# A change to a kernel

A Trainium2 kernel in Tile. Each change is traced through the code before it is run; then its result is given, and at the end why.

## The inputs

From the reference program:

~~~python
D_MODEL = 1024
BATCH = 1
SEQ = 1024
DEPTH = 1
GRID_W = 64
WIN_H_MAX = 8
WIN_W = 16
ATTN_HEADS = 8
ATTN_HEAD_DIM = 64
ATTN_WIDTH = ATTN_HEADS * ATTN_HEAD_DIM
DN_HEADS = 4
DN_HEAD_DIM = 128
DN_WIDTH = DN_HEADS * DN_HEAD_DIM
DN_CONV = 5
DN_CHUNK = 64
D_MIX = ATTN_WIDTH + DN_WIDTH
IN_COLS = 3 * ATTN_WIDTH + 4 * DN_WIDTH + 4 * DN_HEADS
N_GROUPS = 8
EXPERTS_PER_GROUP = 8
N_EXPERTS = N_GROUPS * EXPERTS_PER_GROUP
TOP_K_IN_GROUP = 2
D_EXPERT = D_MODEL // 4
MOE_BLOCK = 256
EPS = 1e-6
kernel_name = 'hybrid_na_gdn_hmoe_block'
_drawn_inputs = setup_inputs
def setup_inputs(seed: int = 0) -> dict:
    key = jax.random.key(seed)
    ks = jax.random.split(key, 24)
    f32 = jnp.float32
    nrm = lambda k, shape, s: jax.random.normal(k, shape, f32) * s
    gain = lambda k, shape: 1.0 + 0.01 * jax.random.normal(k, shape, f32)
    L = DEPTH
    dt = jnp.exp(jax.random.uniform(ks[9], (L, 2, DN_HEADS), f32, np.log(1e-3), np.log(1e-1)))
    return {
        'x': nrm(ks[0], (BATCH, SEQ, D_MODEL), 1.0),
        'ln1_g': gain(ks[1], (L, D_MODEL)),
        'w_in': nrm(ks[2], (L, D_MODEL, IN_COLS), D_MODEL ** -0.5),
        'attn_q_norm_g': gain(ks[3], (L, ATTN_HEAD_DIM)),
        'attn_k_norm_g': gain(ks[4], (L, ATTN_HEAD_DIM)),
        'attn_rpb': nrm(ks[5], (L, ATTN_HEADS, 2 * WIN_H_MAX - 1, 2 * WIN_W - 1), 0.1),
        'attn_out_norm_g': gain(ks[6], (L, ATTN_WIDTH)),
        'dn_conv_w': nrm(ks[7], (L, DN_CONV, 3 * DN_WIDTH), DN_CONV ** -0.5),
        'dn_a_log': jnp.log(jax.random.uniform(ks[8], (L, 2, DN_HEADS), f32, 1.0, 16.0)),
        'dn_dt_bias': dt + jnp.log(-jnp.expm1(-dt)),
        'dn_out_norm_g': gain(ks[10], (L, DN_HEAD_DIM)),
        'w_out': nrm(ks[11], (L, D_MIX, D_MODEL), D_MIX ** -0.5),
        'ln2_g': gain(ks[12], (L, D_MODEL)),
        'router_group_w': nrm(ks[13], (L, D_MODEL, N_GROUPS), D_MODEL ** -0.5),
        'router_group_b': nrm(ks[14], (L, N_GROUPS), 0.01),
        'router_expert_w': nrm(ks[15], (L, D_MODEL, N_EXPERTS), D_MODEL ** -0.5),
        'router_expert_b': nrm(ks[16], (L, N_EXPERTS), 0.01),
        'expert_w_gate': nrm(ks[17], (L, N_EXPERTS, D_MODEL, D_EXPERT), D_MODEL ** -0.5),
        'expert_w_up': nrm(ks[18], (L, N_EXPERTS, D_MODEL, D_EXPERT), D_MODEL ** -0.5),
        'expert_w_down': nrm(ks[19], (L, N_EXPERTS, D_EXPERT, D_MODEL), D_EXPERT ** -0.5),
    }
def setup_inputs(seed=0):
    import zlib
    import numpy as np
    out = dict(_drawn_inputs(seed))
    spreads = {}
    factors = {'ln1_g': 3.419,
     'attn_q_norm_g': 5.32,
     'attn_k_norm_g': 5.974,
     'attn_out_norm_g': 5.575,
     'dn_out_norm_g': 6.419,
     'ln2_g': 4.292,
     'router_group_b': 5.399,
     'router_expert_b': 6.69}
    for name, (base, spread) in spreads.items():
        noise = np.random.default_rng([zlib.crc32(name.encode()), seed]).standard_normal(out[name].shape)
        drawn = base * np.exp(spread * noise) if base else spread * noise
        out[name] = __import__('jax').numpy.asarray(drawn.astype(out[name].dtype))
    for name, factor in factors.items():
        out[name] = (out[name] * factor).astype(out[name].dtype)
    return out
~~~

## The kernel

This version passes the check below. Parts that the changes do not touch are left out, as marked.

~~~python
from contextlib import ExitStack
import concourse.bass as bass
import concourse.tile as tile
from concourse import mybir
from concourse.masks import make_identity
from concourse._compat import with_exitstack
F32 = mybir.dt.float32
F32R = mybir.dt.float32r
I32 = mybir.dt.int32
U32 = mybir.dt.uint32
AF = mybir.ActivationFunctionType
OP = mybir.AluOpType
BF16 = mybir.dt.bfloat16
AX = mybir.AxisListType
PSUM = bass.MemoryType.PSUM
DRAM = bass.MemoryType.DRAM
P = 128
S = 1024
D = 1024
NT = S // P
NK = D // P
AH, AD = 8, 64
DH, DD = 4, 128
CH = 64
NCH = S // CH
EPS = 1e-6
NEG = -1.0e30
CAP = 64
OOB = 65536.0
MW = 12
KC0 = (0, 8, 24, 32)
@with_exitstack
def tile_layer(ctx, tc, a, out, dbg=None):
    nc = tc.nc
    pe, act, dve, pool, sp = nc.tensor, nc.scalar, nc.vector, nc.gpsimd, nc.sync
    def dump(name, t):
        if dbg and name in dbg:
            sp.dma_start(dbg[name], t)
    cst = ctx.enter_context(tc.tile_pool(name="cst", bufs=1))
    dram = ctx.enter_context(tc.tile_pool(name="scr", bufs=1, space=DRAM))
    ident = cst.tile([P, P], F32, name="ident")
    make_identity(nc, ident)
    mhalf = cst.tile([P, 32], F32, name="mhalf")
    pool.memset(mhalf, -0.5)
    def rsqrt(dst, src):
        n = src.shape[1]
        pool.tensor_tensor(dst, src, mhalf[:, :n], op=OP.pow)
    mix = ExitStack()
    psF = mix.enter_context(tc.tile_pool(name="psF", bufs=3, space=PSUM))
    prj = ExitStack()
    hpool = prj.enter_context(tc.tile_pool(name="hpool", bufs=1))
    h_hi = hpool.tile([P, NK, S], F32R, name="h_hi")
    h_lo = hpool.tile([P, NK, S], F32R, name="h_lo")
    lng = ExitStack()
    dnp = lng.enter_context(tc.tile_pool(name="dnp", bufs=1, side="right"))
    qkT = dnp.tile([P, 2, DH, S], F32, name="qkT")
    wpl = prj.enter_context(tc.tile_pool(name="wpl", bufs=2))
    psP = ExitStack()
    psB = psP.enter_context(tc.tile_pool(name="psB", bufs=5, space=PSUM, side="right"))
    def load_split(src, cols):
        hi = wpl.tile([P, NK, 256], F32R, name="w_hi")[:, :, :cols]
        lo = wpl.tile([P, NK, 256], F32R, name="w_lo")[:, :, :cols]
        for k in range(0, NK, 2):
            raw = wpl.tile([P, 2, 256], F32, name="w_raw")[:, :, :cols]
            sp.dma_start(raw, src[:, k:k + 2])
            act.activation(hi[:, k:k + 2], raw, AF.Copy)
            dve.tensor_sub(lo[:, k:k + 2], raw, hi[:, k:k + 2].bitcast(F32))
        return hi, lo
    def mm3(dst, st, mv):
        n = len(st)
        for i in range(n):
            (sh, sl), (mh, ml) = st[i], mv[i]
            pe.matmul(dst, sh, mh, start=(i == 0), stop=False)
            pe.matmul(dst, sh, ml, start=False, stop=False)
            pe.matmul(dst, sl, mh, start=False, stop=(i == n - 1))
    e0 = ExitStack()
    xp = e0.enter_context(tc.tile_pool(name="xp", bufs=8, side="right"))
    xs = e0.enter_context(tc.tile_pool(name="xs", bufs=2, side="right"))
    ln1 = cst.tile([P, NK], F32, name="ln1")
    ss = cst.tile([P, 3, NT], F32, name="ss")
    hn = []
    for t in range(NT):
        xt = xp.tile([P, D], F32, name="xt")
        (sp if t % 2 == 0 else act).dma_start(xt, a["x"][t * P:(t + 1) * P, :])
        if t == 3:
            act.dma_start(ln1, a["ln1"])
        hn.append(xt)
    for t in range(NT):
        xt = hn[t]
        sq = xs.tile([P, D], F32, name="sq")
        if t % 2 == 0:
            act.activation(sq, xt, AF.Square, accum_out=ss[:, 0, t:t + 1])
        else:
            dve.tensor_tensor_reduce(sq, xt, xt, 1.0, 0.0, op0=OP.mult, op1=OP.add, accum_out=ss[:, 0, t:t + 1])
        dve.tensor_scalar(ss[:, 1, t:t + 1], ss[:, 0, t:t + 1], 1.0 / D, EPS, op0=OP.mult, op1=OP.add)
        rsqrt(ss[:, 2, t:t + 1], ss[:, 1, t:t + 1])
        dve.tensor_scalar(xt, xt, ss[:, 2, t:t + 1], None, op0=OP.mult)
        if t % 4 == 3:
            t0 = t - 3
            for k in range(NK):
                pt = psB.tile([P, 4, P], F32, name="pB")
# ... lines 102 to 106 left out
                dve.scalar_tensor_tensor(h_lo[:, k, t0 * P:(t0 + 4) * P], pf, ln1[:, k:k + 1], hi.bitcast(F32),
                                         op0=OP.mult, op1=OP.subtract)
    e0.close()
    onesm = cst.tile([P, P], F32, name="onesm")
    pool.memset(onesm, 1.0)
    blk = dnp.tile([P, 2, 64], F32, name="blk")
# ... lines 113 to 115 left out
    sel = dnp.tile([P, 2, P], F32, name="sel")
# ... lines 117 to 119 left out
    tri = dnp.tile([P, 2, 64], F32, name="tri")
# ... lines 121 to 125 left out
    i64 = dnp.tile([P, 64], F32, name="i64")
    dve.tensor_copy(i64[0:64, :], ident[0:64, 0:64])
    dve.tensor_copy(i64[64:128, :], ident[64:128, 64:128])
    ag = dnp.tile([P, 2, DH], F32, name="ag")
# ... lines 130 to 132 left out
    convw = dnp.tile([P, 12, 5], F32, name="convw")
    act.dma_start(convw, a["convw"])
    qkg = cst.tile([P, 2], F32, name="qkg")
# ... lines 136 to 138 left out
    cv = dnw.enter_context(tc.tile_pool(name="cv", bufs=2))
    nat = dnw.enter_context(tc.tile_pool(name="nat", bufs=2))
    dabT = cv.tile([64, S], F32, name="acc")
    whi, wlo = load_split(a["w_dab"], 64)
    for n in range(2):
        pd = psF.tile([P, 512], F32, name="pA")
        mm3(pd[:64, :], [(whi[:, k, :], wlo[:, k, :]) for k in range(NK)],
            [(h_hi[:, k, n * 512:(n + 1) * 512], h_lo[:, k, n * 512:(n + 1) * 512]) for k in range(NK)])
        act.activation(dabT[:, n * 512:(n + 1) * 512], pd[:64, :], AF.Copy)
    step = lambda d, n: n if d == 0 else NCH - 1 - n
    gt = dnp.tile([P, 10, NCH, DH], F32, name="gt")
    X, T1, T2, BETA, G, GC, EGC, DL, C1, C2 = (gt[:, i] for i in range(10))
    egl = dnp.tile([P, 2, NCH, DH], F32, name="egl")
    nE = dnp.tile([P, NCH, DH], F32, name="nE")
    def gates():
        pg = psB.tile([P, 512], F32, name="pB")
# ... lines 155 to 181 left out
        pc = psB.tile([P, 512], F32, name="pB")
# ... lines 183 to 193 left out
    k_d = dram.tile([S, DH, DD], F32, name="k_d")
    v_d = dram.tile([S, DH, DD], F32, name="v_d")
    SA_d = dram.tile([P, NCH, DH, 2, CH], F32, name="SA_d")
    kq = cst.tile([P, 4, NT, DH], F32, name="kq")
    cq = cst.tile([P, 3, NT, DH], F32, name="cq")
    KSS, QSS, NK1, RK = (kq[:, i] for i in range(4))
    def dn_mm(m, wsp):
        whi, wlo = (v[:, :, (m % 2) * P:(m % 2) * P + P] for v in wsp)
        raw = cv.tile([P, S + 4], F32, name="raw")
        pool.memset(raw[:, 0:2], 0.0)
        pool.memset(raw[:, S + 2:S + 4], 0.0)
        for n in range(2):
            pd = psF.tile([P, 512], F32, name="pA")
            mm3(pd, [(whi[:, k, :], wlo[:, k, :]) for k in range(NK)],
                [(h_hi[:, k, n * 512:(n + 1) * 512], h_lo[:, k, n * 512:(n + 1) * 512]) for k in range(NK)])
            act.activation(raw[:, 2 + n * 512:2 + (n + 1) * 512], pd, AF.Copy)
        return raw
    def dn_conv(m, raw):
        sec, h = divmod(m, 4)
        acc = cv.tile([P, S], F32, name="acc")
        act.activation(acc, raw[:, 0:S], AF.Copy, scale=convw[:, m, 0:1])
        for t in range(1, 5):
            dve.scalar_tensor_tensor(acc, raw[:, t:t + S], convw[:, m, t:t + 1], acc, op0=OP.mult, op1=OP.add)
        dst = qkT[:, sec, h, :] if sec < 2 else acc
        act.activation(dst, acc, AF.Silu)
        return dst
    def dn_turn(m, dst):
        sec, h = divmod(m, 4)
        for t in range(0, NT, 4):
            pt = psB.tile([P, 4, P], F32, name="pB")
            for j in range(4):
                pe.transpose(pt[:, j, :], dst[:, (t + j) * P:(t + j + 1) * P], ident)
            if sec < 2:
                sq = nat.tile([P, 4, P], F32, name="sq")
                act.activation(sq, pt, AF.Square)
                dve.tensor_reduce((KSS, QSS)[sec][:, t:t + 4, h], sq, axis=AX.X, op=OP.add)
            if sec != 1:
                nt = nat.tile([P, 4, P], F32, name="nt")
                if sec == 0:
                    act.activation(nt, pt, AF.Copy)
                else:
                    dve.tensor_tensor(nt, pt, NK1[:, t:t + 4, h, None].to_broadcast([P, 4, P]), op=OP.mult)
                pool.dma_start((k_d, v_d)[sec // 2].rearrange("(t p) h e -> p t h e", p=P)[:, t:t + 4, h], nt)
    dec = ExitStack()
    dcp = dec.enter_context(tc.tile_pool(name="dcp", bufs=1, side="right"))
    dc2 = dec.enter_context(tc.tile_pool(name="dc2", bufs=2, side="right"))
    de = dcp.tile([P, NCH, DH, CH], F32, name="de")
    def decay(n):
        dg = dc2.tile([P, 8, CH], F32, name="dg")
        gcb = GC[:, n:n + 2, :].rearrange("p n h -> p (n h)")[:, :, None].to_broadcast([P, 8, CH])
        pool.tensor_tensor(dg, i64[:, None, :].to_broadcast([P, 8, CH]), gcb, op=OP.mult)
        pr = psB.tile([P, 8, CH], F32, name="pB")
# ... lines 246 to 254 left out
    def norms():
# ... lines 256 to 259 left out
        prk = psB.tile([P, 512], F32, name="pB")
# ... lines 261 to 268 left out
    def chunk_mats(n):
        dve.tensor_tensor(de[:, n:n + 2], de[:, n:n + 2], C1[:, n:n + 2, :, None].to_broadcast([P, 2, DH, CH]), op=OP.mult)
        cm = dc2.tile([P, 2, DH, 2, CH], F32, name="cm")
        for j in range(2):
            pG = psB.tile([P, DH, 2, CH], F32, name="pB")
            for hh in range(DH):
                for d in range(2):
                    c0 = step(d, n + j) * CH
                    pe.matmul(pG[d * 64:(d + 1) * 64, hh], qkT[:, 0, hh, c0:c0 + CH], qkT[:, :, hh, c0:c0 + CH],
                              start=True, stop=True)
            dve.tensor_tensor(cm[:, j], pG, de[:, n + j, :, None, :].to_broadcast([P, DH, 2, CH]), op=OP.mult)
        pool.dma_start(SA_d[:, n:n + 2], cm)
# ... lines 281 to 303 left out
    dn_turn(11, last)
    dec.close()
    dnw.close()
    npool = prj.enter_context(tc.tile_pool(name="npool", bufs=2, reuse_waits="tile"))
    z_d = dram.tile([S, DH * DD], F32, name="z_d")
    av_d = dram.tile([S, AH * AD], F32, name="av_d")
    q_d = dram.tile([2, P, 2, 2, 2, S // 2], F32, name="q_d")
    kk_d = dram.tile([2, P, 2, 2, S], F32, name="kk_d")
    border = (2, 3, 0, 1, 6, 4, 7, 5)
    def nat_mm(tp, wsp):
        pd = psF.tile([P, 2, 256], F32, name="pA")
        for j in range(2):
            tk = slice((2 * tp + j) * P, (2 * tp + j + 1) * P)
            mm3(pd[:, j], [(h_hi[:, k, tk], h_lo[:, k, tk]) for k in range(NK)],
                [(wsp[0][:, k, :], wsp[1][:, k, :]) for k in range(NK)])
        return pd
    def nat_out(b, tp, pd):
        kind, half = divmod(b, 2)
        ev = npool.tile([P, 2, 256], F32, name="ev")
        act.activation(ev, pd, AF.Copy)
        dst = (z_d, av_d)[kind][tp * 256:(tp + 1) * 256, half * 256:(half + 1) * 256]
        act.dma_start(dst.rearrange("(j p) c -> p j c", p=P), ev)
    def nat_norm(pd):
        pv = pd.rearrange("p j (h e) -> p (j h) e", e=AD)
        qn = npool.tile([P, 8, AD], F32, name="qn")
        rs = npool.tile([P, 3, 8], F32, name="rsn")
        act.activation(qn, pv, AF.Square)
        dve.tensor_reduce(rs[:, 0], qn, axis=AX.X, op=OP.add)
        dve.tensor_scalar(rs[:, 1], rs[:, 0], 1.0 / AD, EPS, op0=OP.mult, op1=OP.add)
        rsqrt(rs[:, 2], rs[:, 1])
        dve.tensor_tensor(qn, pv, rs[:, 2, :, None].to_broadcast([P, 8, AD]), op=OP.mult)
        return qn
    def nat_turn(b, tp, qn):
        kind, half = divmod(b, 2)
        pt = psF.tile([P, 2, 2, P], F32, name="pA")
        for j in range(2):
            for c in range(2):
                dst = pt[:, c, j]
                if kind == 2:
                    dst = pt[:, c].rearrange("p j t -> p (j t)").rearrange("p (w r x) -> p r w x", w=4, r=4)[:, 2 * j:2 * j + 2]
                pe.transpose(dst, qn[:, j * 4 + c * 2:j * 4 + c * 2 + 2].rearrange("p h e -> p (h e)"), ident)
        gain = qkg[:, kind - 2:kind - 1]
        pf = pt.rearrange("p c j t -> p c (j t)")
        ev = npool.tile([P, 2, 2, 256], F32, name="ev2")
        act.activation(ev[:, 0].bitcast(F32R), pf, AF.Copy, scale=gain)
        dve.scalar_tensor_tensor(ev[:, 1], pf, gain, ev[:, 0], op0=OP.mult, op1=OP.subtract)
        if kind == 3:
            pool.dma_start(kk_d[half].rearrange("p i c t -> p (i c) t")[:, :, tp * 256:(tp + 1) * 256],
                           ev.rearrange("p i c t -> p (i c) t"))
        else:
            dst = q_d[half, :, tp // 2].rearrange("p i c (w y) -> p (i c w) y", w=4)
            pool.dma_start(dst[:, :, tp % 2 * 64:tp % 2 * 64 + 64], ev.rearrange("p i c (w y) -> p (i c w) y", w=4))
    ws = {b: load_split(a["w_nat"][b], 256) for b in border[:2]}
    scn = ExitStack()
    X_d = dram.tile([2, P, 2, 32, 32], F32, name="X_d")
    T_d = dram.tile([P, NCH, DH, CH], F32, name="T_d")
    NH = NCH * DH
    Sv = SA_d.rearrange("(d b r) n h s (e c) -> s d b e (n h) r c", d=2, b=2, e=2)[0]
    inv = ExitStack()
    cbp = inv.enter_context(tc.tile_pool(name="cbp", bufs=1, side="right"))
    cb = cbp.tile([P, NH, 32], F32, name="cb")
    pool.dma_start(cb[0:32], Sv[0, 0, 1].rearrange("m r c -> r m c"))
    pool.dma_start(cb[96:128], Sv[1, 1, 0].rearrange("m r c -> r m c"))
    with tc.tile_pool(name="sy", bufs=1, side="right") as sy:
        sa = sy.tile([P, 2, 32, 32], F32, name="sa")
        sf = sy.tile([P, 2, 32, 32], F32, name="sf")
        xt = sy.tile([P, 2, 32, 32], F32, name="xt")
        tmp = sy.tile([P, 512], F32, name="tmp")
# ... lines 372 to 387 left out
    with tc.tile_pool(name="ty", bufs=1, side="right") as ty:
        TT = ty.tile([P, NH, CH], F32, name="TT")
        XdT = ty.tile([P, NH, 32], F32, name="XdT")
        wt = ty.tile([P, NH, 32], F32, name="wt")
        pool.memset(TT[32:64, :, 0:32], 0.0)
        pool.memset(TT[64:96, :, 32:64], 0.0)
        for m0, m1 in ((0, 16), (16, 64)):
            for d in range(2):
                for b in range(2):
                    p0 = d * 64 + b * 32
                    pool.dma_start(TT[p0:p0 + 32, m0:m1, b * 32:b * 32 + 32],
                                   X_d[d, d * 64 + m0:d * 64 + m1, b].rearrange("m p q -> p m q"))
                    sp.dma_start(XdT[p0:p0 + 32, m0:m1], X_d[1 - d, d * 64 + m0:d * 64 + m1, b].rearrange("m p q -> p m q"))
        for g in range(4):
            ms = range(g * 16, g * 16 + 16)
            gs = slice(g * 16, g * 16 + 16)
            pw = psB.tile([P, 16, 32], F32, name="pB")
            for m in ms:
                pe.matmul(pw[32:64, m % 16], cb[0:32, m], XdT[0:32, m], start=True, stop=True)
                pe.matmul(pw[64:96, m % 16], cb[96:128, m], XdT[96:128, m], start=True, stop=True)
            act.activation(wt[32:64, gs], pw[32:64], AF.Copy)
            dve.tensor_copy(wt[64:96, gs], pw[64:96])
            px = psB.tile([P, 16, 32], F32, name="pB")
            for m in ms:
                pe.matmul(px[0:32, m % 16], wt[32:64, m], TT[32:64, m, 32:64], start=True, stop=True)
                pe.matmul(px[96:128, m % 16], wt[64:96, m], TT[64:96, m, 0:32], start=True, stop=True)
            act.activation(TT[0:32, gs, 32:64], px[0:32], AF.Copy, scale=-1.0)
            dve.tensor_scalar(TT[96:128, gs, 0:32], px[96:128], -1.0, None, op0=OP.mult)
            pool.dma_start(T_d[:, g * 4:g * 4 + 4], TT[:, gs].rearrange("p (n h) c -> p n h c", h=DH))
    inv.close()
    psP.close()
    on_d = dram.tile([2, S, DH * DD], F32, name="on_d")
    sc1 = scn.enter_context(tc.tile_pool(name="sc1", bufs=1, side="right"))
    sc2 = scn.enter_context(tc.tile_pool(name="sc2", bufs=2, side="right"))
    psK = scn.enter_context(tc.tile_pool(name="psK", bufs=1, space=PSUM, side="right"))
    hf = [slice(d * 64, d * 64 + 64) for d in range(2)]
    atb = [sc1.tile([P, 2, DH, 2, CH], F32, name=f"at{i}") for i in range(2)]
    wb = [sc1.tile([P, DH, 2, DD], F32, name=f"w{i}") for i in range(2)]
# ... lines 426 to 429 left out
    for n in range(NCH):
        ch = [slice(step(d, n) * CH, step(d, n) * CH + CH) for d in range(2)]
        kn = sc2.tile([P, DH, DD], F32, name="kn")
        vn = sc2.tile([P, DH, DD], F32, name="vn")
        at, w = atb[n % 2], wb[n % 2]
# ... lines 435 to 440 left out
        kd = sc2.tile([P, DH, DD], F32, name="kd")
# ... lines 442 to 444 left out
        else:
            r = sc2.tile([P, DH, DD], F32, name="r")
            pk = psK.tile([P, DH, DD], F32, name="pk")
# ... lines 448 to 451 left out
        pw = psK.tile([P, DH, DD], F32, name="pw")
# ... lines 453 to 457 left out
        if n < NCH - 1:
            sn = sc2.tile([P, DH, 2, DD], F32, name="sn")
            for g in range(0, DH, 2):
                ps = psK.tile([P, 2, 2, DD], F32, name=f"ps{g}")
                for h in range(g, g + 2):
                    pe.matmul(ps[:, h - g], kd[:, h], w[:, h], start=True, stop=True)
                if n == 0:
                    dve.tensor_copy(sn[:, g:g + 2], ps)
                else:
                    pool.tensor_tensor(sn[:, g:g + 2], st[:, g:g + 2],
                                       egl[:, :, n, g:g + 2].rearrange("p d h -> p h d")[:, :, :, None].to_broadcast([P, 2, 2, DD]),
                                       op=OP.mult)
                    dve.tensor_tensor(sn[:, g:g + 2], ps, sn[:, g:g + 2], op=OP.add)
        o = sc2.tile([P, DH, DD], F32, name="o")
        if n > 0:
            po = psK.tile([P, DH, DD], F32, name="po")
# ... lines 474 to 477 left out
        po = psK.tile([P, DH, DD], F32, name="po")
        for h in range(DH):
            for d in range(2):
                pe.matmul(po[hf[d], h], at[hf[d], 0, h, d], w[hf[d], h, d], start=True, stop=True)
        if n == 0:
            dve.tensor_copy(o, po)
        else:
            dve.tensor_tensor(o, po, o, op=OP.add)
        for d in range(2):
            pool.dma_start(on_d[d, ch[d]], o[hf[d]].rearrange("p h e -> p (h e)"))
        if n < NCH - 1:
            st = sn
    todo = []
    for bi, b in enumerate(border):
        if bi + 1 < len(border) and border[bi + 1] not in ws:
            ws[border[bi + 1]] = load_split(a["w_nat"][border[bi + 1]], 256)
        for tp in range(NT // 2):
            pd = nat_mm(tp, ws[b])
            if todo:
                nat_turn(*todo.pop())
            if b // 2 < 2:
                nat_out(b, tp, pd)
            else:
                todo.append((b, tp, nat_norm(pd)))
    nat_turn(*todo.pop())
    scn.close()
    lng.close()
    prj.close()
    atp = mix.enter_context(tc.tile_pool(name="atp", bufs=1, reuse_waits="tile"))
    e4 = ExitStack()
    a1 = e4.enter_context(tc.tile_pool(name="a1", bufs=1, side="right", reuse_waits="tile"))
    a2 = e4.enter_context(tc.tile_pool(name="a2", bufs=2, side="right", reuse_waits="tile"))
    psQ = mix.enter_context(tc.tile_pool(name="psQ", bufs=2, space=PSUM, side="right", reuse_waits="tile"))
    aTs = [p.tile([P, AH // 2, S // 2], F32, name="aT") for p in (a1, atp)]
    vw = a1.tile([P, 4, 4, AH * AD], F32, name="vw")
    for w in range(4):
        for r in range(4):
            src = av_d.rearrange("(g r c) f -> r c g f", g=4, r=4)[r, KC0[w]:KC0[w] + 32]
            sp.dma_start(vw[r * 32:(r + 1) * 32, w], src)
    blocks = [(half, pr, w, h) for half in range(2) for pr in range(AH // 2) for w in range(4) for h in range(2)]
    qks, lgs, bts, pvs, pTs = {}, {}, {}, {}, {}
    def load_qk(half, pr):
        q2 = a2.tile([P, 2, 512], F32R, name="q2")
        k2 = a2.tile([P, 2, 768], F32R, name="k2")
        kl = a2.tile([64, 2, 768], F32R, name="kl")
        heads = lambda v: v.rearrange("(h e) t -> e h t", h=2)
        ks = slice(half * 256, half * 256 + 768)
        for u in range(2):
            pool.dma_start(q2[u * 64:(u + 1) * 64], heads(q_d[pr // 2, :, half, u, pr % 2]))
            pool.dma_start(k2[u * 64:(u + 1) * 64], heads(kk_d[pr // 2, :, 0, pr % 2, ks]))
        pool.dma_start(kl, heads(kk_d[pr // 2, :, 1, pr % 2, ks]))
        qks[half, pr] = q2, k2, kl
    def attn_logits(i):
        half, pr, w, h = blocks[i]
        if w == 0 and h == 0:
            if i == 0:
                load_qk(0, 0)
            if i + 8 < len(blocks):
                load_qk(*blocks[i + 8][:2])
        if h == 0:
            bts[i // 2] = a2.tile([P, 2, 384], F32, name="bt")
            sp.dma_start(bts[i // 2], a["bias"][pr, w * 2 + half])
        q2, k2, kl = qks[half, pr]
        kv = lambda t: t.rearrange("p (r c) -> p r c", c=64)[:, :, KC0[w]:KC0[w] + 32]
        pq = psQ.tile([P, 384], F32, name="pq")
        pqv = pq.rearrange("p (r c) -> p r c", c=32)
        pe.matmul(pqv, q2[:, h, w * P:(w + 1) * P], kv(k2[:, h]), start=True, stop=False)
        pe.matmul(pqv, q2[0:64, h, w * P:(w + 1) * P], kv(kl[:, h]), start=False, stop=True)
        mx = a2.tile([P, 4], F32, name="mx", bufs=4)
        lg = lgs[i] = a2.tile([P, 384], F32, name="lg", bufs=4)
        dve.tensor_tensor_reduce(lg, pq, bts[i // 2][:, h], 1.0, NEG, op0=OP.add, op1=OP.max, accum_out=mx[:, 0:1])
        dve.tensor_scalar(mx[:, 1:2], mx[:, 0:1], -1.0, None, op0=OP.mult)
        act.activation(lg, lg, AF.Exp, bias=mx[:, 1:2], accum_out=mx[:, 2:3])
        dve.reciprocal(mx[:, 3:4], mx[:, 2:3])
        dve.tensor_scalar(lg, lg, mx[:, 3:4], None, op0=OP.mult)
    def attn_turn(i):
        lg = lgs.pop(i)
        pt = psQ.tile([P, 4, P], F32, name="pt")
        for g in range(3):
            pe.transpose(pt[:, g], lg[:, g * P:(g + 1) * P], ident)
        pTs[i] = a2.tile([P, 3, P], F32, name="pT")
        act.activation(pTs[i], pt[:, 0:3], AF.Copy)
    def attn_values(i):
        half, pr, w, h = blocks[i]
        if h == 0:
            pvs[i // 2] = psQ.tile([P, P], F32, name="pv", bufs=1)
        pv, pT, hc = pvs[i // 2], pTs.pop(i), (pr * 2 + h) * AD
        for g in range(3):
            pe.matmul(pv[h * 64:h * 64 + 64], vw[:, w, half + g, hc:hc + AD], pT[:, g], start=(g == 0), stop=(g == 2))
        if h == 1:
            av = aTs[half][:, pr].rearrange("p (r c) -> p r c", c=64)[:, :, w * 16:w * 16 + 16]
            return dve.tensor_copy(av, pv.rearrange("p (r c) -> p r c", c=16))
    rc = mix.enter_context(tc.tile_pool(name="rc", bufs=1, reuse_waits="tile"))
    o2 = mix.enter_context(tc.tile_pool(name="o2", bufs=2, reuse_waits="tile"))
    wop = mix.enter_context(tc.tile_pool(name="wop", bufs=1, reuse_waits="tile"))
    dng = rc.tile([P, 1], F32, name="dng")
    sp.dma_start(dng, a["dng"])
    aog = rc.tile([P, AH // 2], F32, name="aog")
    sp.dma_start(aog, a["aog"])
    def load_wo(half):
        hi = wop.tile([P, 4, D], F32R, name="wo_hi")
        lo = wop.tile([P, 4, D], F32R, name="wo_lo")
        for k in range(4):
            for n in range(0, D, 512):
                raw = wop.tile([P, 512], F32, name="wo_raw", bufs=2)
                sp.dma_start(raw, a["w_out"][:, half * 4 + k, n:n + 512])
                act.activation(hi[:, k, n:n + 512], raw, AF.Copy)
                dve.tensor_sub(lo[:, k, n:n + 512], raw, hi[:, k, n:n + 512].bitcast(F32))
        return hi, lo
    xd_d = dram.tile([S, D], F32, name="xd_d")
    dns = {}
    def dn_pre(t):
        tk = slice(t * P, (t + 1) * P)
        zt = o2.tile([P, DH, DD], F32, name="zt")
        sp.dma_start(zt.rearrange("p h e -> p (h e)"), z_d[tk])
        ot = o2.tile([P, DH, DD], F32, name="ot")
        ob = o2.tile([P, DH, DD], F32, name="ob")
        sp.dma_start(ot.rearrange("p h e -> p (h e)"), on_d[0, tk])
        sp.dma_start(ob.rearrange("p h e -> p (h e)"), on_d[1, tk])
        x2 = o2.tile([P, D], F32, name="x2", bufs=5)
        sp.dma_start(x2, a["x"][tk, :])
        act.activation(zt, zt, AF.Silu)
        dve.tensor_tensor(ot, ot, ob, op=OP.add)
        act.activation(ob, ot, AF.Square)
        ms = o2.tile([P, 3, DH], F32, name="ms")
        dve.tensor_reduce(ms[:, 0], ob, axis=AX.X, op=OP.add)
        dve.scalar_tensor_tensor(ms[:, 1], ms[:, 0], 1.0 / DD, cq[:, 2, t], op0=OP.mult, op1=OP.mult)
        dve.tensor_scalar(ms[:, 1], ms[:, 1], EPS, None, op0=OP.add)
        rsqrt(ms[:, 2], ms[:, 1])
        dve.tensor_tensor(ms[:, 2], ms[:, 2], cq[:, 1, t], op=OP.mult)
        for h in range(DH):
            dve.scalar_tensor_tensor(ot[:, h], ot[:, h], ms[:, 2, h:h + 1], zt[:, h], op0=OP.mult, op1=OP.mult)
        dns[t] = ot, x2
    def dn_turn2(t):
        ot, x2 = dns[t]
        pt = psF.tile([P, DH, P], F32, name="pA")
        for h in range(DH):
            pe.transpose(pt[:, h], ot[:, h], ident)
        d_hi = o2.tile([P, DH, P], F32R, name="t_hi")
        d_lo = o2.tile([P, DH, P], F32R, name="t_lo")
        act.activation(d_hi, pt, AF.Copy, scale=dng)
        dve.scalar_tensor_tensor(d_lo, pt, dng, d_hi.bitcast(F32), op0=OP.mult, op1=OP.subtract)
        dns[t] = d_hi, d_lo, x2
    def dn_mm2(t):
        d_hi, d_lo, x2 = dns.pop(t)
        for n in range(2):
            pw = psF.tile([P, 512], F32, name="pA")
            cs = slice(n * 512, (n + 1) * 512)
            mm3(pw, [(d_hi[:, k], d_lo[:, k]) for k in range(4)], [(wo[0][:, k, cs], wo[1][:, k, cs]) for k in range(4)])
            dve.tensor_tensor(x2[:, cs], pw, x2[:, cs], op=OP.add)
        pool.dma_start(xd_d[t * P:(t + 1) * P], x2)
    tbl = dram.tile([64 * S, 4], I32, name="tbl")
    tblv = tbl.rearrange("(b p r) w -> b p r w", p=P, r=32)
    ln2 = rc.tile([P, 2, NK], F32, name="ln2")
    wr = rc.tile([P, NK, 72], F32, name="wr")
    br = rc.tile([P, 72], F32, name="br")
    iot = rc.tile([P, 64], F32, name="iot")
    tokc = rc.tile([P, NT], F32, name="tokc")
    before = rc.tile([P, P], BF16, name="before")
    onesb = rc.tile([P, P], BF16, name="onesb")
    oh = rc.tile([P, NT, 64], BF16, name="oh")
    x2_d = dram.tile([S, D], F32, name="x2_d")
    fa = rc.tile([P, 2, NT], F32, name="fa")
    def router_consts():
        pad = rc.tile([P, 32, 4], I32, name="pad")
# ... lines 643 to 653 left out
        pool.affine_select(before, onesb, pattern=[[1, P]], compare_op=OP.is_gt, fill=0.0, base=0, channel_multiplier=-1)
    aos, rts, placed = {}, {}, []
    def ao_pre(t):
        aT = aTs[t // 4][:, :, t % 4 * P:t % 4 * P + P]
        x2 = o2.tile([P, D], F32, name="x2", bufs=5)
        sp.dma_start(x2, xd_d[t * P:(t + 1) * P])
        sq = o2.tile([P, AH // 2, P], F32, name="zt")
        act.activation(sq, aT, AF.Square)
        a_hi = o2.tile([P, AH // 2, P], F32R, name="t_hi")
        a_lo = o2.tile([P, AH // 2, P], F32R, name="t_lo")
        dve.tensor_tensor(aT, aT, aog[:, :, None].to_broadcast([P, AH // 2, P]), op=OP.mult)
        act.activation(a_hi, aT, AF.Copy)
        dve.tensor_sub(a_lo, aT, a_hi.bitcast(F32))
        aos[t] = x2, sq, a_hi, a_lo
    def ao_mm(t):
        x2, sq, a_hi, a_lo = aos[t]
        tk = slice(t * P, (t + 1) * P)
        psa = psQ.tile([P, 384], F32, name="pq")
        for pr in range(AH // 2):
            pe.matmul(psa[:, 0:1], sq[:, pr], onesm[:, 0:1], start=(pr == 0), stop=(pr == 3))
        dve.tensor_scalar(fa[:, 0, t:t + 1], psa[:, 0:1], 1.0 / (AH * AD), EPS, op0=OP.mult, op1=OP.add)
        rsqrt(fa[:, 1, t:t + 1], fa[:, 0, t:t + 1])
        for n in range(2):
            pw = psF.tile([P, 512], F32, name="pA")
# ... lines 678 to 683 left out
    def router_turn(t):
        x2 = aos.pop(t)[0]
        rt = o2.tile([P, 64], F32, name="rt")
        xT = o2.tile([P, NK, P], F32, name="xTr")
        act.activation(xT.rearrange("p k t -> p (k t)"), x2, AF.Square, accum_out=rt[:, 0:1])
        dve.tensor_scalar(rt[:, 1:2], rt[:, 0:1], 1.0 / D, EPS, op0=OP.mult, op1=OP.add)
        rsqrt(rt[:, 2:3], rt[:, 1:2])
        for g in range(2):
            pt = psQ.tile([P, 4, P], F32, name="pt")
            for k in range(4):
                pe.transpose(pt[:, k], x2[:, (g * 4 + k) * P:(g * 4 + k + 1) * P], ident)
            if g == 0:
                act.activation(xT[:, g * 4:g * 4 + 4], pt, AF.Copy)
            else:
                dve.tensor_copy(xT[:, g * 4:g * 4 + 4], pt)
        rts[t] = rt, xT
    def router_pick(t):
        rt, xT = rts[t]
        pl = psQ.tile([P, 384], F32, name="pq")
        for k in range(NK):
            pe.matmul(pl[:, :72], xT[:, k], wr[:, k], start=(k == 0), stop=(k == NK - 1))
        lg = o2.tile([P, 72], F32, name="rlg")
        dve.scalar_tensor_tensor(lg, pl[:, :72], rt[:, 2:3], br, op0=OP.mult, op1=OP.add)
        mi = o2.tile([P, 2, 8], U32, name="mi")
        mf = o2.tile([P, 2, 8], F32, name="mf")
# ... lines 709 to 715 left out
        ig = o2.tile([P, 8, 8], F32, name="ig")
# ... lines 717 to 721 left out
        gk = o2.tile([P, 3, 2], F32, name="gk")
        GATE, EID, RNK = (gk[:, i] for i in range(3))
        dve.scalar_tensor_tensor(EID, gs.to_broadcast([P, 2]), 8.0, mf[:, 1, 0:2], op0=OP.mult, op1=OP.add)
        o64 = o2.tile([P, 2, 64], F32, name="o64")
# ... lines 726 to 732 left out
        row = o2.tile([P, 2, 4], I32, name="row", bufs=NT)
# ... lines 734 to 738 left out
    def router_rank(t):
        o64, EID, RNK, row = rts.pop(t)
        pn = psQ.tile([P, P], F32, name="pv", bufs=1)
        for u in range(t):
            pe.matmul(pn[:, :64], onesb, oh[:, u], start=(u == 0), stop=False)
        pe.matmul(pn[:, :64], before, oh[:, t], start=(t == 0), stop=True)
        for c in range(2):
            dve.scalar_tensor_tensor(o64[:, c], o64[:, c], 1.0, pn[:, :64], op0=OP.mult, op1=OP.mult, accum_out=RNK[:, c:c + 1])
        slot = o2.tile([P, 2], I32, name="slot", bufs=NT)
        dve.scalar_tensor_tensor(slot, EID, float(S), RNK, op0=OP.mult, op1=OP.add)
        for c in range(2):
            ins = pool.indirect_dma_start(out=tbl, out_offset=bass.IndirectOffsetOnAxis(ap=slot[:, c:c + 1], axis=0),
                                          in_=row[:, c], in_offset=None)
            for i in placed:
                tc.declare_no_dep(ins.ins, i.ins, reason="every token and expert has its own slot")
            placed.append(ins)
    stages = ((ao_pre, 1), (ao_mm, 0), (router_turn, -1), (router_pick, -2), (router_rank, -3))
    tail = [(f, i + o) for i in range(-1, NT + 3) for f, o in stages if 0 <= i + o < NT]
    wo = load_wo(1)
    dn_pre(0)
    nb = len(blocks)
    for i in range(nb + 3):
        if i < nb:
            attn_logits(i)
        if 0 <= i - 2 < nb:
            attn_turn(i - 2)
        if 0 <= i - 3 < nb:
            last = attn_values(i - 3)
        t, q = divmod(i - 1, 4)
        if q == 0 and 0 <= t < NT - 1:
            dn_pre(t + 1)
        if q == 1 and 0 <= t < NT:
            dn_turn2(t)
        if q == 3 and 0 <= t < NT:
            dn_mm2(t)
        if i == 33:
            router_consts()
            wo = load_wo(0)
        if i > 38 and i % 2 == 0 and not (tail[0][0] is ao_pre and tail[0][1] == 4):
            f, t = tail.pop(0)
            f(t)
    e4.close()
    mwA = ctx.enter_context(tc.tile_pool(name="mwA", bufs=4, side="right", reuse_waits="tile"))
    def load_w(mw, e, eng=sp, after=None, how=mybir.DependencyClass.Sync, w=None, parts=(0, 1, 2)):
        if w is None:
            w = mw.tile([P, 3, 2048], F32, name="we")
        for i in parts:
            ins = eng.dma_start(w[:, i], a[("w_gate", "w_up", "w_down")[i]][e].rearrange("(p k) f -> p (k f)", p=P))
            if after is not None:
                tc.add_manual_dep(ins.ins, after.ins.name, mybir.DependencyInfo(how, mybir.DependencyReason.DATA),
                                  reason="more urgent transfers first")
        return w
    steps = [(gp, gp * 8 + j) for j in range(8) for gp in range(4)]
    wt = {}
    pace = [steps[i // 2][1] + 32 * (i % 2) for i in range(4)]
    for f, t in [(None, 0)] + tail:
        ins = f(t) if f else last
        if f is None or f is ao_mm and 4 <= t < 7:
            e = pace.pop(0)
            wt.setdefault(e % 32, []).append(load_w(mwA, e, after=ins))
    cnt = rc.tile([1, 64], F32, name="cnt")
    lim = rc.tile([1, 14], F32, name="lim")
    over = o2.tile([P, D], F32, name="x2", bufs=5)[0:1, :64 * 14].rearrange("p (e i) -> p e i", i=14)
    ci = cst.tile([1, 128], I32, name="ci")
    pn = psQ.tile([P, P], F32, name="pv", bufs=1)
    for u in range(NT):
        pe.matmul(pn[0:1, :64], onesb[:, 0:1], oh[:, u], start=(u == 0), stop=(u == NT - 1))
    dve.tensor_copy(cnt, pn[0:1, :64])
    dve.tensor_tensor(ci[:, 0:32], cnt[:, 0:32], cnt[:, 32:64], op=OP.max)
    pool.iota(lim, pattern=[[CAP, 14]], base=2 * CAP, channel_multiplier=0, allow_small_or_imprecise_dtypes=True)
    dve.tensor_tensor(over, cnt[:, :, None].to_broadcast([1, 64, 14]), lim[:, None, :].to_broadcast([1, 64, 14]), op=OP.is_gt)
    dve.tensor_reduce(cnt, over, axis=AX.X, op=OP.add)
    dve.tensor_copy(ci[:, 64:128], cnt)
    dve.tensor_reduce(lim[:, 0:1], cnt, axis=AX.X, op=OP.add)
    dve.tensor_copy(ci[:, 32:33], lim[:, 0:1])
    mix.close()
    m1 = ctx.enter_context(tc.tile_pool(name="m1", bufs=1, reuse_waits="tile"))
    m2 = ctx.enter_context(tc.tile_pool(name="m2", bufs=2, reuse_waits="tile"))
    mwB = ctx.enter_context(tc.tile_pool(name="mwB", bufs=2, reuse_waits="tile"))
    psX = ctx.enter_context(tc.tile_pool(name="psX", bufs=2, space=PSUM, reuse_waits="tile"))
    ln2p = m1.tile([P, NK], F32, name="ln2p")
    act.dma_start(ln2p, a["ln2"][:, 1])
    tS = [m1.tile([P, 32, 4], I32, name=f"tS{i}") for i in range(2)]
    tv = tbl.rearrange("(d e r) w -> d r e w", d=2, r=S)
    for tl in range(2):
        for d in range(2):
            (act, sp)[d].dma_start(tS[tl][d * 64:(d + 1) * 64], tv[d, tl * CAP:(tl + 1) * CAP])
    LA = 3
    xgb = [m1.tile([P, D], F32, name=f"xg{i}") for i in range(LA + 1)]
    xg2 = [m1.tile([P, D], F32, name=f"xh{i}") for i in range(2)]
    for x in xgb + xg2:
        dve.memset(x, 0.0)
    rows = {gp: [] for gp in range(4)}
    def gather(xg, meta, n):
        return pool.indirect_dma_start(out=xg[:n], out_offset=None, in_=x2_d, in_offset=bass.IndirectOffsetOnAxis(ap=meta[:n, 0:1], axis=0),
                                bounds_check=S - 1, oob_is_err=False)
    def turn(xg, n):
        xT = m2.tile([P, NK, P], F32, name="xT", bufs=3)
        for g in range(2):
            pt = psX.tile([P, 4, P], F32, name="pt")
            for k in range(4):
                pe.transpose(pt[:, k, :n], xg[:n, g * 4 + k:D:NK], ident[:n, :n])
            dve.tensor_tensor(xT[:, g * 4:g * 4 + 4, :n], pt[:, :, :n],
                              ln2p[:, g * 4:g * 4 + 4, None].to_broadcast([P, 4, n]), op=OP.mult)
        return xT
    def experts(ws, meta, xT, gp, between=None):
        n = CAP * len(ws)
        mf = meta.bitcast(F32)
        pp = psX.tile([P, 2, 256], F32, name="pp")
        order = [(k, d) for k in range(NK) for d in range(len(ws))]
        if between is None:
            order.sort(key=lambda kd: kd[1])
        for k, d in order:
            pe.matmul(pp[d * CAP:(d + 1) * CAP], xT[:, k, d * CAP:(d + 1) * CAP],
                      ws[d][:, 0:2, k * 256:(k + 1) * 256], start=(k == 0), stop=(k == NK - 1))
        if between:
            between()
        sg = m2.tile([P, 256], F32, name="sg")
        act.activation(sg[:n], pp[:n, 0], AF.Silu, scale=mf[:n, 3:4])
        dve.scalar_tensor_tensor(sg[:n], pp[:n, 1], mf[:n, 3:4], sg[:n], op0=OP.mult, op1=OP.mult)
        ph = psX.tile([P, 2, P], F32, name="ph", bufs=1)
        for k in range(2):
            pe.transpose(ph[:, k, :n], sg[:n, k:256:2], ident[:n, :n])
        hT = m2.tile([P, 2, P], F32, name="hT")
        act.activation(hT[:, :, :n], ph[:, :, :n], AF.Copy)
        yg = m2.tile([P, D], F32, name="yg", bufs=3)
        for c in range(2):
            cs = slice(c * 512, (c + 1) * 512)
            po = psX.tile([P, 512], F32, name="po")
            for k in range(2):
                for d, w in enumerate(ws):
                    pe.matmul(po[d * CAP:(d + 1) * CAP], hT[:, k, d * CAP:(d + 1) * CAP],
                              w[:, 2, k * D + c * 512:k * D + (c + 1) * 512], start=(k == 0), stop=(k == 1))
            dve.tensor_scalar(yg[:n, cs], po[:n], mf[:n, 2:3], None, op0=OP.mult)
        ins = pool.indirect_dma_start(out=out, out_offset=bass.IndirectOffsetOnAxis(ap=meta[:n, 0:1], axis=0), in_=yg[:n],
                                      in_offset=None, bounds_check=S - 1, oob_is_err=False, compute_op=OP.add)
        if gp is None:
            return
        for g, ii in rows.items():
            if g != gp:
                for i in ii:
                    tc.declare_no_dep(ins.ins, i.ins, reason="rows of the tokens of other groups")
        rows[gp].append(ins)
    NS = len(steps)
    more, xTs = {}, {}
    def second(i):
        e = steps[i][1]
        more[i] = nc.values_load(ci[:, e:e + 1], min_val=0, max_val=S)
        with tc.If(more[i] > CAP):
            gather(xg2[i % 2], tS[1][:, e], P)
    for i in range(LA):
        ins = gather(xgb[i], tS[0][:, steps[i][1]], P)
    xTs[0] = turn(xgb[0], P)
    second(0)
    for i in range(NS):
        gp, e = steps[i]
        if i + 2 < NS:
            f = steps[i + 2][1]
            mw = mwB if i % 3 == 0 else mwA
            args = (pool, ins, mybir.DependencyClass.NoSync) if i == 0 else ()
            if i + 2 < NS - 1:
                wt[f] = (load_w(mw, f, *args), load_w(mw, f + 32, *args))
            else:
                wt[f] = [load_w(mw, f + 32 * d, parts=(0, 1)) for d in range(2)]
                for d in range(2):
                    load_w(mw, f + 32 * d, w=wt[f][d], parts=(2,))
        if i + LA < NS:
            gather(xgb[(i + LA) % (LA + 1)], tS[0][:, steps[i + LA][1]], P)
        def ahead():
            if i + 1 < NS:
                xTs[i + 1] = turn(xgb[(i + 1) % (LA + 1)], P)
        experts(wt[e], tS[0][:, e], xTs[i], gp, ahead if i + 1 < NS else None)
        if i + 1 < NS:
            second(i + 1)
        with tc.If(more[i] > CAP):
            experts(wt[e], tS[1][:, e], turn(xg2[i % 2], P), gp, list)
    rest = nc.values_load(ci[:, 32:33], min_val=0, max_val=S)
    with tc.If(rest > 0):
        with tc.For_i(0, 64) as e:
            left = nc.values_load(ci[:, bass.ds(e + 64, 1)], min_val=0, max_val=14)
            with tc.For_i(0, left) as i:
                w = load_w(mwA, e)
                meta = m2.tile([P, 4], I32, name="meta")
                sp.dma_start(meta[:CAP], tbl[bass.ds(e * S + i * CAP + 2 * CAP, CAP)])
                gather(xg2[0], meta, CAP)
                experts([w], meta, turn(xg2[0], CAP), None)
def layout(inputs):
    import numpy as np
    g = {k: np.asarray(v) for k, v in inputs.items()}
    a = {}
    col = lambda v, n: np.ascontiguousarray(v.reshape(n, P).T)
    a["x"] = g["x"][0]
    a["ln1"] = col(g["ln1_g"][0], NK)
    w = g["w_in"][0]
    wk = lambda cols: w[:, cols].reshape(NK, P, -1).transpose(1, 0, 2)
    dq = 3 * AH * AD
    order = [dq + s * 512 + h * P for s in (1, 0, 2) for h in range(4)]
    a["w_dn"] = np.stack([np.concatenate([wk(slice(c, c + P)) for c in order[i:i + 2]], 2) for i in range(0, 12, 2)])
    cw = g["dn_conv_w"][0]
    a["convw"] = np.ascontiguousarray(np.stack([cw[:, c - dq:c - dq + P].T for c in order], 1))
    dab0 = 3584
    wd = np.zeros((P, NK, 64), np.float32)
    for d in range(2):
        for ab in range(2):
            wd[:, :, d * 32 + ab * 4:d * 32 + ab * 4 + 4] = wk(slice(dab0 + ab * 8 + d * 4, dab0 + ab * 8 + d * 4 + 4))
    a["w_dab"] = wd
    a["w_nat"] = np.stack([wk(slice(c, c + 256)) for c in (3072, 3328, 1024, 1280, 0, 256, 512, 768)])
    a["qkg"] = np.stack([np.tile(g[k][0], 2) for k in ("attn_q_norm_g", "attn_k_norm_g")], 1)
    a["aog"] = col(g["attn_out_norm_g"][0], 4)
    a["dng"] = g["dn_out_norm_g"][0][:, None]
    l2 = g["ln2_g"][0]
    a["ln2"] = np.stack([col(l2, NK), l2.reshape(P, NK)], 1)
    a["w_r"] = np.concatenate([g["router_group_w"][0], g["router_expert_w"][0]], 1).reshape(NK, P, 72).transpose(1, 0, 2)
    a["b_r"] = np.concatenate([g["router_group_b"][0], g["router_expert_b"][0]])[None]
    a["w_gate"], a["w_up"], a["w_down"] = (g[f"expert_w_{n}"][0] for n in ("gate", "up", "down"))
    a["w_out"] = g["w_out"][0].reshape(NK, P, D).transpose(1, 0, 2)
    rpb = g["attn_rpb"][0]
    bias = np.full((AH // 2, 8, P, 2, 384), NEG, np.float32)
    qr, qc = np.divmod(np.arange(P), 16)
    kr, kc = np.divmod(np.arange(384), 32)
    for w in range(4):
        for half in range(2):
            r, c = (half * 8 + qr)[:, None], (w * 16 + qc)[:, None]
            rr, cc = (half * 4 + kr)[None], (KC0[w] + kc)[None]
            r0, c0 = np.clip(r - 4, 0, 8), np.clip(c - 8, 0, 48)
            ok = (rr >= r0) & (rr < r0 + 8) & (cc >= c0) & (cc < c0 + 16)
            qi, ki = np.nonzero(ok)
            for h in range(AH):
                bias[h // 2, w * 2 + half, qi, h % 2, ki] = rpb[h, (rr - r + 7)[qi, ki], (cc - c + 15)[qi, ki]]
    a["bias"] = bias
    a["a_log"], a["dt_bias"] = g["dn_a_log"][0], g["dn_dt_bias"][0]
    return {k: np.ascontiguousarray(v) for k, v in a.items()}
def kernel(**inputs):
    import concourse.bacc as bacc
    from concourse.bass_utils import run_bass_kernel_spmd
    arrays = layout(inputs)
    nc = bacc.Bacc("TRN2", target_bir_lowering=False, num_devices=1)
    args = {k: nc.dram_tensor(f"in_{k}", v.shape, mybir.dt.from_np(v.dtype), kind="ExternalInput").ap()
            for k, v in arrays.items()}
    out = nc.dram_tensor("out", (S, D), F32, kind="ExternalOutput").ap()
    with tile.TileContext(nc) as tc:
        tile_layer(tc, args, out)
    r = run_bass_kernel_spmd(nc, [{f"in_{k}": v for k, v in arrays.items()}], core_ids=[0])
    return r.results[0]["out"].reshape(1, S, D)
~~~

## The check

Each version is built for the chip and then run in the instruction-level simulator with its race detector on. The run must end, and the outputs must be finite and agree with the reference within bounds. A version can fail by a data race, a semaphore race, a deadlock, NaN or inf, wrong values, a read of memory that it has not written, or a refusal by the build. The simulator fills memory that was never written with NaN and refuses most reads of bytes that still belong to an earlier tile. Tile gives a tile its slot at its first write; tiles of one tag take their slots in the order in which the code first writes them, while other ready work may be reordered; a deadlock over slots is found when the kernel is built. The race detector takes semaphore waits and drains, with what follows from them, as order. Queue order serves between TensorE's matmuls and transposes, except in the row-tile case below; on another engine it does not order a compute instruction's write after an earlier compute instruction's read, whatever the distance. It also counts as data races, when nothing orders them, two engines on one PSUM bank and 32-partition quadrant, reads included; two matmuls from different row tiles of one tiling mode into one bank and quadrant; and two Pool instructions in which different Q7 cores both read or both write the same 16 partitions, the cores being counted from each operand's start partition. A wait on an engine's compute instruction covers its earlier compute instructions. Most reads of SBUF or PSUM bytes last written under another tensor's name are refused, padding included.

## Change 1, to the kernel above

~~~diff
--- before.py
+++ after.py
@@ -493,22 +493,19 @@
             ws[border[bi + 1]] = load_split(a["w_nat"][border[bi + 1]], 256)
         for tp in range(NT // 2):
             pd = nat_mm(tp, ws[b])
-            if todo:
-                nat_turn(*todo.pop())
             if b // 2 < 2:
                 nat_out(b, tp, pd)
             else:
                 todo.append((b, tp, nat_norm(pd)))
-    nat_turn(*todo.pop())
+            if len(todo) > 1:
+                nat_turn(*todo.pop(0))
     scn.close()
     lng.close()
-    prj.close()
-    atp = mix.enter_context(tc.tile_pool(name="atp", bufs=1, reuse_waits="tile"))
     e4 = ExitStack()
     a1 = e4.enter_context(tc.tile_pool(name="a1", bufs=1, side="right", reuse_waits="tile"))
     a2 = e4.enter_context(tc.tile_pool(name="a2", bufs=2, side="right", reuse_waits="tile"))
     psQ = mix.enter_context(tc.tile_pool(name="psQ", bufs=2, space=PSUM, side="right", reuse_waits="tile"))
-    aTs = [p.tile([P, AH // 2, S // 2], F32, name="aT") for p in (a1, atp)]
+    aTs = [a1.tile([P, AH // 2, S // 2], F32, name="aT")]
     vw = a1.tile([P, 4, 4, AH * AD], F32, name="vw")
     for w in range(4):
         for r in range(4):
@@ -567,6 +564,12 @@
         if h == 1:
             av = aTs[half][:, pr].rearrange("p (r c) -> p r c", c=64)[:, :, w * 16:w * 16 + 16]
             return dve.tensor_copy(av, pv.rearrange("p (r c) -> p r c", c=16))
+    for i in range(3):
+        attn_logits(i)
+    nat_turn(*todo.pop())
+    prj.close()
+    atp = mix.enter_context(tc.tile_pool(name="atp", bufs=1, reuse_waits="tile"))
+    aTs.append(atp.tile([P, AH // 2, S // 2], F32, name="aT"))
     rc = mix.enter_context(tc.tile_pool(name="rc", bufs=1, reuse_waits="tile"))
     o2 = mix.enter_context(tc.tile_pool(name="o2", bufs=2, reuse_waits="tile"))
     wop = mix.enter_context(tc.tile_pool(name="wop", bufs=1, reuse_waits="tile"))
@@ -758,7 +761,7 @@
     dn_pre(0)
     nb = len(blocks)
     for i in range(nb + 3):
-        if i < nb:
+        if 3 <= i < nb:
             attn_logits(i)
         if 0 <= i - 2 < nb:
             attn_turn(i - 2)
@@ -814,7 +817,7 @@
     mix.close()
     m1 = ctx.enter_context(tc.tile_pool(name="m1", bufs=1, reuse_waits="tile"))
     m2 = ctx.enter_context(tc.tile_pool(name="m2", bufs=2, reuse_waits="tile"))
-    mwB = ctx.enter_context(tc.tile_pool(name="mwB", bufs=2, reuse_waits="tile"))
+    mwB = ctx.enter_context(tc.tile_pool(name="mwB", bufs=3, reuse_waits="tile"))
     psX = ctx.enter_context(tc.tile_pool(name="psX", bufs=2, space=PSUM, reuse_waits="tile"))
     ln2p = m1.tile([P, NK], F32, name="ln2p")
     act.dma_start(ln2p, a["ln2"][:, 1])
@@ -823,17 +826,16 @@
     for tl in range(2):
         for d in range(2):
             (act, sp)[d].dma_start(tS[tl][d * 64:(d + 1) * 64], tv[d, tl * CAP:(tl + 1) * CAP])
-    LA = 3
+    LA = 2
     xgb = [m1.tile([P, D], F32, name=f"xg{i}") for i in range(LA + 1)]
-    xg2 = [m1.tile([P, D], F32, name=f"xh{i}") for i in range(2)]
-    for x in xgb + xg2:
+    for x in xgb:
         dve.memset(x, 0.0)
     rows = {gp: [] for gp in range(4)}
     def gather(xg, meta, n):
         return pool.indirect_dma_start(out=xg[:n], out_offset=None, in_=x2_d, in_offset=bass.IndirectOffsetOnAxis(ap=meta[:n, 0:1], axis=0),
                                 bounds_check=S - 1, oob_is_err=False)
     def turn(xg, n):
-        xT = m2.tile([P, NK, P], F32, name="xT", bufs=3)
+        xT = m2.tile([P, NK, P], F32, name="xT")
         for g in range(2):
             pt = psX.tile([P, 4, P], F32, name="pt")
             for k in range(4):
@@ -885,21 +887,19 @@
         e = steps[i][1]
         more[i] = nc.values_load(ci[:, e:e + 1], min_val=0, max_val=S)
         with tc.If(more[i] > CAP):
-            gather(xg2[i % 2], tS[1][:, e], P)
+            gather(xgb[i % (LA + 1)], tS[1][:, e], P)
     for i in range(LA):
         ins = gather(xgb[i], tS[0][:, steps[i][1]], P)
     xTs[0] = turn(xgb[0], P)
     second(0)
     for i in range(NS):
         gp, e = steps[i]
-        if i + 2 < NS:
-            f = steps[i + 2][1]
-            mw = mwB if i % 3 == 0 else mwA
+        for n in range(4 if i == 0 else 2 * i + 5, min(2 * i + 7, 2 * NS)):
+            f = steps[n // 2][1]
+            mw = mwA if n % 7 < 4 else mwB
             args = (pool, ins, mybir.DependencyClass.NoSync) if i == 0 else ()
-            if i + 2 < NS - 1:
-                wt[f] = (load_w(mw, f, *args), load_w(mw, f + 32, *args))
-            else:
-                wt[f] = [load_w(mw, f + 32 * d, parts=(0, 1)) for d in range(2)]
+            wt.setdefault(f, []).append(load_w(mw, f + n % 2 * 32, *args, parts=(0, 1, 2) if n < 2 * NS - 2 else (0, 1)))
+            if n == 2 * NS - 1:
                 for d in range(2):
                     load_w(mw, f + 32 * d, w=wt[f][d], parts=(2,))
         if i + LA < NS:
@@ -911,7 +911,7 @@
         if i + 1 < NS:
             second(i + 1)
         with tc.If(more[i] > CAP):
-            experts(wt[e], tS[1][:, e], turn(xg2[i % 2], P), gp, list)
+            experts(wt[e], tS[1][:, e], turn(xgb[i % (LA + 1)], P), gp, list)
     rest = nc.values_load(ci[:, 32:33], min_val=0, max_val=S)
     with tc.If(rest > 0):
         with tc.For_i(0, 64) as e:
@@ -920,8 +920,8 @@
                 w = load_w(mwA, e)
                 meta = m2.tile([P, 4], I32, name="meta")
                 sp.dma_start(meta[:CAP], tbl[bass.ds(e * S + i * CAP + 2 * CAP, CAP)])
-                gather(xg2[0], meta, CAP)
-                experts([w], meta, turn(xg2[0], CAP), None)
+                gather(xgb[0], meta, CAP)
+                experts([w], meta, turn(xgb[0], CAP), None)
 def layout(inputs):
     import numpy as np
     g = {k: np.asarray(v) for k, v in inputs.items()}
~~~

### Trace

1. The diff in order.
- The `nat_turn` call moves after `nat_norm`, taking the oldest entry once `len(todo) > 1`; it touches `qn`, `ev2` and psF `pA`.
- `prj.close()` and `atp` move below three early `attn_logits` calls and the last `nat_turn`. `aTs` begins with the `a1` tile and gets the `atp` tile by append.
- The main loop issues logits only for `3 <= i < nb`.
- `mwB` goes from 2 to 3 buffers, `LA` from 3 to 2, and `xT` from 3 to 2. `xg2` is removed, and overflow gathers go to `xgb[i % (LA + 1)]`.
- Expert weights are loaded one tile `n` at a time, with `mwA if n % 7 < 4 else mwB`.
- The final loop uses `xgb[0]`.

2. Does the new `todo` order lose an entry? `border` ends in 6, 4, 7, 5, so only those 16 trips append. The first append leaves one entry; every later trip appends a second and pops index 0. After (5, 3) exactly that entry remains, and the later `nat_turn(*todo.pop())` takes it. Two `qn` tiles are live at most: `nat_norm` of trip k+1 writes after the turn of k-1 was emitted, and npool has 2 slots. psF `pA` has 3 slots, with one `pd` read by the norm and one `pt`. All first writes follow the earlier tile's readers in code order, so no slot cycle forms.

3. Do the early logits read rows that are not yet written? Blocks 0 to 2 are half 0, pr 0. At i=0 `load_qk(0, 0)` and `load_qk(*blocks[8][:2])`, which is (0, 1), both use `pr // 2` = 0: `q_d[0]` and `kk_d[0]`. Those come from b=4 and b=6, all turned by then. The pending turn (5, 3) writes `q_d[1]`, which is read from pr 2 onward, later in the code. Tile follows the DRAM tiles' accesses.

4. Attention slots. `lg` and `mx` have 4: logits 0, 1 and 2 fill three, then i=2 turns 0, i=3 writes the fourth and turns 1, and i=4 reuses slot 0 after its turn. `bt` has 2: pairs 0 and 1 are live and pair 2 comes at i=4, after pair 0's readers. `pq` has 2, and its reader `tensor_tensor_reduce` lies in the same call. `q2` has 2: (0,0) and (0,1) are resident and the third load is at i=8, after block 7's logits in code order. In this range the order differs from before only by the missing loop calls. `aTs[1]` is first needed by `attn_values` at half 1, long after `aTs.append(...)`.

5. Does the closed stack leave the last `nat_turn` without a buffer? It uses `ident` and `qkg` in `cst`, psF in `mix`, and npool in `prj`; `prj.close()` stands after it. `lng` held `dnp`, which nothing there names. `prj` is on the left and a1/a2 on the right, so each side still closes last-in first-out. PSUM: psF 3 banks plus psQ 2 + 2 + 1 = 8. psK went with `scn.close()`.

6. Space while `prj` and a1/a2 coexist.
- Left: cst 2720 (512+128+32+96+512+32+512+384+512), h_hi and h_lo 65536, wpl 16384+16384+4096 = 36864, npool 4096+4096+192+8192 = 16576. Sum 121696.
- Right: a1 8192+32768 = 40960; a2 8192+12288+12288+6144+128+6144+3072 = 48256. Sum 89216.
- Total 210912 of about 208 KiB (224 KiB less the 16 KiB scratch, as the Trainium skill's SBUF page gives it). It fits by about 1,900 bytes.

7. Space in the expert phase.
- mwA 4×24576 = 98304; mwB 3×24576 = 73728.
- m1: 32 + 1024 + 3×4096 = 13344.
- m2: xT 8192, sg 2048, hT 2048, yg 12288, meta 64 = 24640.
- cst 2720.
- Total 212736, leaving about 100 bytes. This is close, and a `cst` tile in a left-out line would matter; none is printed there, and the later lines name no other. On the printed lines it fits.

8. Weight slots. Before the loop `pace` puts n=0..3 in mwA, matching `n % 7 < 4`. At i=0, `range(4, 7)` gives n=4, 5, 6, all in mwB, three slots. At i=1, n=7, 8 go to mwA over n=0, 1, whose readers (`experts` of step 0 and its overflow `If`) were emitted in trip 0. At i=3, n=11, 12 go to mwB over 4, 5, used in step 2. In general n=2i+5 and 2i+6 replace 2i-2 and 2i-1, step i-1. Trip i needs 2i and 2i+1, both loaded by trip i-2. At i=28, n=61 and 62, the latter with parts 0 and 1; at i=29, `range(63, 64)` loads n=63 parts 0 and 1, then part 2 for both `wt[f][0]` and `wt[f][1]`. Trips 30 and 31 have empty ranges. Append order is e then e+32, as `ws[d]` expects, and keys `e % 32` of the prefetch agree with `steps`. No part is left unwritten.

9. At i=0 `args` gives `(pool, ins, NoSync)`; `ins` is the second prologue gather, on the same engine and earlier. `parts` is passed by keyword, so the call binds properly.

10. Can an overflow gather destroy rows still needed? `second(i+1)` writes `xgb[(i+1) % 3]` after `ahead()` has turned that buffer into `xTs[i+1]`. Trip i+1 gathers i+3 into `xgb[i % 3]`, whose overflow reader `turn(xgb[i % (LA + 1)], P)` was in trip i. Its `ahead()` reads `xgb[(i+2) % 3]`, a third buffer. `second(0)` follows `turn(xgb[0], P)`. Three buffers carry three distinct roles; Tile orders the remaining WAR pairs.

11. Stale rows: rows skipped by `oob_is_err=False` keep older contents, and `dve.memset(x, 0.0)` covers all of `xgb`, so they are written and finite. The scatter skips the same indices with `bounds_check=S - 1`. The pad values are in left-out `router_consts`.

12. Is `xT` with 2 slots enough? `experts` issues all its xT matmuls before `between()`, so when `xTs[i+1]` is written, xT[i] has had its last read emitted. The overflow xT then takes a slot whose readers precede it, and xT[i+2] comes after the matmuls of step i+1. No tile waits on a later instruction.

13. The last loop gathers 64 rows to `xgb[0]`, already fully written; all prior readers are earlier. `load_w(mwA, e)` takes mwA slots whose users are done.

14. Weighing: no race, stale read or slot cycle was found. The riskiest new access is the overflow gather into a shared `xgb` buffer, closed by `ahead()` running inside `experts` before `second(i + 1)`. The tightest constraint is the margin of about 100 bytes in step 7, which fits on the printed lines. The forecast is that the version should pass, with a build refusal for space as the leading alternative.

Verdict before the run: it passes the check (chance of passing: 82 in 100).

### Result

The version passed the check.

## Why change 1 passed

A near version deadlocked:

~~~text
DeadlockException: Deadlock detected!
Tile we_8631 (needed by I-8632, InstDMACopy from kernel.py::789) is waiting for a slot of tag 'we' (without tag= or offset=, a tile's tag is its name) of pool 'mwA' (bufs=4); all of that tag's slots are held by we_7661, we_7825, we_7944, we_8064.
Tile xg2_8447 (needed by I-8451, InstMemset from kernel.py::833) is waiting for a slot of tag 'xg2' (without tag= or offset=, a tile's tag is its name) of pool 'm1' (bufs=1); all of that tag's slots are held by xg2_8446.
[cut]
~~~

From that version to this one:

~~~diff
--- before.py
+++ after.py
@@ -829,6 +829,5 @@
     LA = 2
     xgb = [m1.tile([P, D], F32, name=f"xg{i}") for i in range(LA + 1)]
-    xg2 = m1.tile([P, D], F32, name="xg2")
-    for x in xgb + [xg2]:
+    for x in xgb:
         dve.memset(x, 0.0)
     rows = {gp: [] for gp in range(4)}
@@ -865,5 +864,5 @@
         hT = m2.tile([P, 2, P], F32, name="hT")
         act.activation(hT[:, :, :n], ph[:, :, :n], AF.Copy)
-        yg = m2.tile([P, D], F32, name="yg")
+        yg = m2.tile([P, D], F32, name="yg", bufs=3)
         for c in range(2):
             cs = slice(c * 512, (c + 1) * 512)
@@ -889,5 +888,5 @@
         more[i] = nc.values_load(ci[:, e:e + 1], min_val=0, max_val=S)
         with tc.If(more[i] > CAP):
-            gather(xg2, tS[1][:, e], P)
+            gather(xgb[i % (LA + 1)], tS[1][:, e], P)
     for i in range(LA):
         ins = gather(xgb[i], tS[0][:, steps[i][1]], P)
@@ -910,8 +909,8 @@
                 xTs[i + 1] = turn(xgb[(i + 1) % (LA + 1)], P)
         experts(wt[e], tS[0][:, e], xTs[i], gp, ahead if i + 1 < NS else None)
-        with tc.If(more[i] > CAP):
-            experts(wt[e], tS[1][:, e], turn(xg2, P), gp, list)
         if i + 1 < NS:
             second(i + 1)
+        with tc.If(more[i] > CAP):
+            experts(wt[e], tS[1][:, e], turn(xgb[i % (LA + 1)], P), gp, list)
     rest = nc.values_load(ci[:, 32:33], min_val=0, max_val=S)
     with tc.If(rest > 0):
@@ -922,6 +921,6 @@
                 meta = m2.tile([P, 4], I32, name="meta")
                 sp.dma_start(meta[:CAP], tbl[bass.ds(e * S + i * CAP + 2 * CAP, CAP)])
-                gather(xg2, meta, CAP)
-                experts([w], meta, turn(xg2, CAP), None)
+                gather(xgb[0], meta, CAP)
+                experts([w], meta, turn(xgb[0], CAP), None)
 def layout(inputs):
     import numpy as np
~~~

The expert phase could most easily have broken over tile names in `m1`, a pool with `bufs=1`. With `LA = 2` the list `xgb = [m1.tile([P, D], F32, name=f"xg{i}") for i in range(LA + 1)]` makes tiles named `xg0`, `xg1` and `xg2`. The near version added `xg2 = m1.tile([P, D], F32, name="xg2")`, so two live tiles shared the tag `xg2` and its one slot.

The message says so: `xg2_8447`, needed by I-8451, an `InstMemset`, waits for the slot held by `xg2_8446`. That memset is in `for x in xgb + [xg2]:`. The holder is likely `xgb[2]`, written first and used by gathers and turns throughout the later loop; part of that loop stands behind the second memset, so it cannot be released before it. The line on `we_8631`, whose `mwA` slots are all held, is likely a consequence: the experts that would free them stand behind the stuck memset.

The passing version drops that tile and has `for x in xgb:`, so each tag in `m1` has one tile. The kernel before change 1 named its overflow tiles `xh0` and `xh1`, which kept them apart from `xg0` to `xg3`.

The deciding rule, that without `tag=` or `offset=` a tile's tag is its name and that one tag shares the pool's `bufs` slots unless the tile gives its own `bufs=`, is in the message and the code.

On a chip. No chip run of this version is shown, and a pass in the simulator leaves that open.

The trace in hindsight. Recounting gives the same 210912 bytes in step 6, 212736 in step 7, and the same slot turnover for `n % 7 < 4` in step 8.

Steps 8, 10 and 12 carry the pass, since they show that weights, gather buffers and `xT` slots each follow their earlier readers. The tile names in `m1` were never compared, although the near version broke exactly there; in the printed version they are distinct.

The run settles the margin of step 7 for the build. Step 7 rested on no `cst` tile being in left-out lines, and step 11 left the pad values to `router_consts`.

To carry over. When a change alters a count that generates tile names, such as `name=f"xg{i}"` over `range(LA + 1)`, list the resulting names and compare them with every other tile of that pool: without `tag=` or `offset=`, equal names share one tag's slots, the pool's `bufs` unless the tile gives its own `bufs=`, and with one slot two tiles deadlock the build when the first one's remaining uses stand behind the second one's first write.
